# A change to a kernel

A Trainium2 kernel in Tile. Each change is traced through the code before it is run; then its result is given, and at the end why.

## The inputs

From the reference program:

~~~python
D_MODEL = 1024
BATCH = 1
SEQ = 512
DEPTH = 2
N_MIXERS = 2
N_RWKV_LAYERS = (DEPTH + 1) // 2
N_GMLP_LAYERS = DEPTH // 2
N_MEM = 256
RWKV_HEAD = 64
RWKV_HEADS = D_MODEL // RWKV_HEAD
LORA_DECAY = 64
LORA_AAA = 64
LORA_GATE = 160
GN_EPS = 64e-5
GMLP_CHUNK = 128
GMLP_WIDTH = 2 * D_MODEL
GMLP_GROUP_DIM = 128
GMLP_GROUPS = GMLP_WIDTH // GMLP_GROUP_DIM
XATTN_HEADS = 4
XATTN_HEAD_DIM = D_MODEL // XATTN_HEADS
D_FF = 2816
RMS_EPS = 1e-6
kernel_name = "rwkv7_gmlp_interleaved_macaron_memxattn"
~~~

The reference program's inputs, by name, type and shape:

~~~text
x: float32 [1, 512, 1024]
mem: float32 [1, 256, 1024]
mem_norm: float32 [1024]
mem_w_kv: float32 [1024, 2048]
ffn1_norm: float32 [2, 1024]
ffn1_w_in: float32 [2, 1024, 5632]
ffn1_w_out: float32 [2, 2816, 1024]
mix_norm: float32 [2, 1024]
xattn_norm: float32 [2, 1024]
xattn_wq: float32 [2, 1024, 1024]
xattn_wo: float32 [2, 1024, 1024]
ffn2_norm: float32 [2, 1024]
ffn2_w_in: float32 [2, 1024, 5632]
ffn2_w_out: float32 [2, 2816, 1024]
rwkv_mu: float32 [1, 6, 1024]
rwkv_w_rkv: float32 [1, 1024, 3072]
rwkv_w0: float32 [1, 1024]
rwkv_w1: float32 [1, 1024, 64]
rwkv_w2: float32 [1, 64, 1024]
rwkv_a0: float32 [1, 1024]
rwkv_a1: float32 [1, 1024, 64]
rwkv_a2: float32 [1, 64, 1024]
rwkv_g1: float32 [1, 1024, 160]
rwkv_g2: float32 [1, 160, 1024]
rwkv_k_k: float32 [1, 1024]
rwkv_k_a: float32 [1, 1024]
rwkv_r_k: float32 [1, 16, 64]
rwkv_ln_w: float32 [1, 1024]
rwkv_ln_b: float32 [1, 1024]
rwkv_w_o: float32 [1, 1024, 1024]
gmlp_w_uv: float32 [1, 1024, 4096]
gmlp_v_norm: float32 [1, 2048]
gmlp_w_s: float32 [1, 16, 128, 128]
gmlp_b_s: float32 [1, 16, 128]
gmlp_w_o: float32 [1, 2048, 1024]
final_norm: float32 [1024]
~~~

## The kernel

This version passes the check below. Parts that the changes do not touch are left out, as marked.

~~~python
import math
from contextlib import ExitStack
import numpy as np
import concourse.bass as bass
import concourse.tile as tile
from concourse import mybir
F32 = mybir.dt.float32
F32R = mybir.dt.float32r
AF = mybir.ActivationFunctionType
ALU = mybir.AluOpType
PSUM = bass.MemoryType.PSUM
DRAM = bass.MemoryType.DRAM
P = 128
C = 1024
T = 512
NT = T // P
KC = C // P
NF = 22
NMEM = 256
N_L1 = KC * 288
HID = 2048
CH = 64
NCH = T // CH
RMS_EPS = 1e-6
GN_EPS = 64e-5
DECAY = math.exp(-0.5)
MU, W0, A0, KK, KA, RK, VN = 0, 6, 7, 8, 9, 10, 11
NCOL = 13
I_ID, I_MA, I_M32, I_IND, I_SEL = 0, 128, 256, 288, 512
NCON = 640
FFN_GROUPS = (range(0, 6), range(6, 14), range(14, 22))
class Trunk:
    def __init__(self, ctx, tc, ins, out, plan):
# ... lines 34 to 38 left out
        self.const = ctx.enter_context(tc.tile_pool(name="const", bufs=1))
        self.dram = ctx.enter_context(tc.tile_pool(name="dram", bufs=1, space=DRAM))
        self.small = ctx.enter_context(tc.tile_pool(name="small", bufs=2))
        self.con = self.const.tile([P, NCON], F32, name="con")
        nc.sync.dma_start(self.con, ins["consts"])
        self.cols = self.const.tile([P, NCOL, KC], F32, name="cols")
        nc.sync.dma_start(self.cols, ins["cols"])
        self.mhalf = self.const.tile([P, 32], F32, name="mhalf")
        nc.gpsimd.memset(self.mhalf, -0.5)
        self.ident = self.con[:, I_ID : I_ID + P]
        self.kv_scr = [self.dram.tile([P, 1024], F32, name=f"kv_scr{h}") for h in range(4)]
        self.m_scr = self.dram.tile([2, P, 1024], F32, name="m_scr")
        self.mem_todo = True
        self.x_scr = self.dram.tile([NT, P, C], F32, name="x_scr")
    def pool(self, stack, name, bufs, side=None, space=None):
        kw = dict(name=name, bufs=bufs, reuse_waits="tile")
        if side:
            kw["side"] = side
        if space:
            kw["space"] = space
        return stack.enter_context(self.tc.tile_pool(**kw))
    def open_w(self, stack, raw, split):
        self.wraw = self.pool(stack, "wraw", raw)
        self.wspl = self.pool(stack, "wspl", split)
    def open_main(self, stack):
        self.psp = self.pool(stack, "psp", 8, space=PSUM)
        self.open_w(stack, 3, 5)
        self.xp = self.pool(stack, "xp", 1)
        self.actp = self.pool(stack, "actp", 2)
        self.t2 = self.pool(stack, "t2", 2)
        self.tA = self.pool(stack, "tA", 2)
        self.gp = self.pool(stack, "gp", 1)
    def psum(self):
        return self.psp.tile([P, 512], F32, tag="ps", name="ps")
    def act_tile(self, name):
        hi = self.actp.tile([P, KC, T], F32R, tag="a_hi", name=name + "_hi")
        lo = self.actp.tile([P, KC, T], F32R, tag="a_lo", name=name + "_lo")
        return hi, lo
    def split(self, hi, lo, src, eng=None):
        self.nc.scalar.copy(hi, src)
        for i in range(0, hi.shape[-1], 512) if eng is self.nc.gpsimd else ():
            s = slice(i, i + 512)
            eng.tensor_tensor(lo[:, s], src[:, s], hi[:, s].bitcast(F32), ALU.subtract)
        if eng is not self.nc.gpsimd:
            self.nc.vector.tensor_tensor(lo, src, hi.bitcast(F32), ALU.subtract)
    def wload(self, src, n=1024, eng=None):
        raw = self.wraw.tile([P, n], F32, tag="raw", name="wraw")
        self.nc.sync.dma_start(raw, src)
        hi = self.wspl.tile([P, n], F32R, tag="whi", name="whi")
        lo = self.wspl.tile([P, n], F32R, tag="wlo", name="wlo")
        self.split(hi, lo, raw, eng)
        return hi, lo
    def mm3(self, ps, l, r, start, stop):
        mm = self.nc.tensor.matmul
        mm(ps, l[0], r[0], start=start, stop=False)
        mm(ps, l[0], r[1], start=False, stop=False)
        mm(ps, l[1], r[0], start=False, stop=stop)
    def gemm_a(self, ps, w, act, n0=0, n1=T, nk=KC):
        for k in range(nk):
            self.mm3(
                ps[:, n0:n1],
                [q[:, k * P : (k + 1) * P] for q in w],
                [q[:, k, n0:n1] for q in act],
                k == 0,
                k == nk - 1,
            )
    def gemm_b(self, act, src, nch, evac, nt=NT, nbs=2, stag=0, lead=0, first=None):
        nk = 2 * nch
        for nb in range(nbs):
            ps = [self.psum() for _ in range(nt)]
            st = stag if nb == nbs - 1 else nch if lead and nb == 0 else 0
            def step(t, ch, w):
                for a in range(2):
                    k = 2 * ch + a
                    self.mm3(
                        ps[t],
                        [q[:, k, t * P : (t + 1) * P] for q in act],
                        [q[:, a * 512 : (a + 1) * 512] for q in w],
                        k == 0,
                        k == nk - 1,
                    )
# ... lines 120 to 132 left out
    def bcast_row(self, pool, row, n, tag):
        t = pool.tile([P, n], F32, tag=tag, name=tag)
        self.nc.scalar.dma_start(t, row.partition_broadcast(P))
        return t
    def sumsq(self, src, n, eps, prev=None):
        nc = self.nc
        for i in range(0, src.shape[-1], 512):
            junk = self.t2.tile([P, 512], F32, tag="t2b", name="junk")
            ss = self.small.tile([P, 1], F32, tag="ss", bufs=4, name="ss")
            nc.scalar.activation(junk, src[:, i : i + 512], AF.Square, accum_out=ss)
            ms = self.small.tile([P, 1], F32, tag="ms", bufs=8, name="ms")
            nc.vector.tensor_scalar(ms, ss, 1.0 / n, eps if prev is None else prev, ALU.mult, ALU.add)
            prev = ms
        return prev
    def rsqrt(self, ms):
        rs = self.small.tile([P, 1], F32, tag="rs", bufs=4, name="rs")
        self.nc.gpsimd.tensor_tensor(rs, ms, self.mhalf[:, 0:1], ALU.pow)
        return rs
    def rstd(self, src, n, eps):
        return self.rsqrt(self.sumsq(src, n, eps))
    def norm_t(self, src, gain, dst, ms=None, xn=None):
        nc = self.nc
        ms = self.sumsq(src, C, RMS_EPS) if ms is None else self.sumsq(src[:, 512:], C, RMS_EPS, ms)
        rs = self.rsqrt(ms)
        xn = self.tA.tile([P, 1024], F32, tag="xn", name="xn") if xn is None else xn
# ... lines 158 to 160 left out
        def transposes():
            for h in range(2):
                ps = self.psum()
                for j in range(4):
                    k = 4 * h + j
                    nc.tensor.transpose(ps[:, j * P : (j + 1) * P], xn[:, k * P : (k + 1) * P], self.ident)
                dst(h, ps.rearrange("p (k t) -> p k t", k=4))
        return transposes
    def norm_into(self, act, t, src, gain, ms=None):
        def dst(h, ps):
            sl = (slice(None), slice(4 * h, 4 * h + 4), slice(t * P, (t + 1) * P))
            self.split(act[0][sl], act[1][sl], ps)
        return self.norm_t(src, gain, dst, ms)
    def load_x(self, src):
        self.x = self.xp.tile([P, NT, C], F32, tag="x", name="x")
        for t in range(NT):
            self.nc.sync.dma_start(self.x[:, t, :], src[t])
    def begin(self, i):
# ... lines 179 to 185 left out
        if kind == "rwkv":
            self.hT = self.r1.tile([P, KC, T + 1], F32, tag="h", name="hT")
            self.nc.gpsimd.memset(self.hT[:, :, 0:1], 0.0)
            self.pre = self.r1.tile([P, N_L1 + 2 * C], F32, tag="L", name="pre")
            self.nc.scalar.dma_start(self.pre[:, :N_L1], self.ins["lora_1"])
        else:
            self.nT = self.act_tile("nT")
    def norm_next(self, i, t, ms=None):
# ... lines 194 to 196 left out
        if kind == "final":
            ms = self.sumsq(src, C, RMS_EPS) if ms is None else self.sumsq(src[:, 512:], C, RMS_EPS, ms)
            rs = self.rsqrt(ms)
            y = self.tA.tile([P, 1024], F32, tag="xn", name="y")
# ... lines 201 to 205 left out
        elif kind == "rwkv":
            nc.sync.dma_start(self.x_scr[t], src)
            def dst(h, ps):
                nc.scalar.copy(self.hT[:, 4 * h : 4 * h + 4, 1 + t * P : 1 + (t + 1) * P], ps)
            o = N_L1 + (t % 2) * C
            return self.norm_t(src, self.gain, dst, ms, self.pre[:, o : o + C])
        else:
            return self.norm_into(self.nT, t, src, self.gain, ms)
    def add_x(self, scale, final, nxt):
        def evac(t, nb, ps):
            xs = self.x[:, t, nb * 512 : (nb + 1) * 512]
            if scale == 1.0:
                self.nc.vector.tensor_tensor(xs, ps, xs, ALU.add)
            else:
                self.nc.vector.scalar_tensor_tensor(xs, ps, scale, xs, ALU.mult, ALU.add)
            if final and nb == 0:
                if t == 0:
                    self.begin(nxt)
                mss[t] = self.sumsq(xs, C, RMS_EPS)
            if final and nb == 1:
                self.defer.append(self.norm_next(nxt, t, mss[t]))
        mss = {}
        return evac
    def flush(self, n=None):
        for _ in range(len(self.defer) if n is None else n):
            self.defer.pop(0)()
    def ffn(self, l, which, nxt):
# ... lines 233 to 236 left out
        def finish(hT, j, pg, pu):
            s = self.t2.tile([P, T], F32, tag="t2a", name="silu")
            nc.scalar.activation(s, pg, AF.Silu)
            h = self.t2.tile([P, T], F32, tag="t2b", name="h")
            nc.vector.tensor_tensor(h, pu, s, ALU.mult)
            self.split(hT[0][:, j, :], hT[1][:, j, :], h)
        for gi, fs in enumerate(FFN_GROUPS):
# ... lines 244 to 269 left out
            self.gemm_b(
# ... lines 271 to 273 left out
                self.add_x(0.5, last, nxt),
                stag=len(fs) // 2 if last else 0,
            )
    def mem_prep(self):
        nc = self.nc
        self.mem_todo = False
        gain = self.tA.tile([P, C], F32, tag="xn", name="mgain")
        nc.scalar.dma_start(gain, self.ins["mem_norm"].partition_broadcast(P))
        for t in range(2):
            m = self.tA.tile([P, C], F32, tag="m", name="m")
            nc.scalar.dma_start(m, self.ins["mem"][t * P : (t + 1) * P, :])
            def dst(h, ps, t=t):
                o = self.t2.tile([P, 4, P], F32, tag="t2a", name="mo")
                nc.scalar.copy(o, ps)
                d = self.m_scr[h].rearrange("p (k t) -> p k t", k=4)
                nc.scalar.dma_start(d[:, :, t * P : (t + 1) * P], o)
            self.defer.append(self.norm_t(m, gain, dst, xn=m))
    def mem_load(self):
        mT = self.r1.tile([P, 2, KC, NMEM], F32R, tag="h", name="mT")
        for i in range(4):
            raw = self.wraw.tile([P, 512], F32, tag="raw", name="mraw")
            self.nc.sync.dma_start(raw, self.m_scr[i // 2][:, (i % 2) * 512 : (i % 2) * 512 + 512])
            self.split(*[mT[:, j, 2 * i : 2 * i + 2, :].rearrange("p k t -> p (k t)") for j in range(2)], raw)
        self.mT = mT[:, 0], mT[:, 1]
    def mem_k(self):
# ... lines 299 to 301 left out
        for i in range(2 * KC):
# ... lines 303 to 308 left out
            for k in range(4):
# ... lines 310 to 316 left out
                if k % 2 == 1:
                    yield
            if h == 1:
                o = self.mst.tile([P, NMEM], F32, tag="kst", name="kst")
                nc.scalar.copy(o, ps[:, :NMEM])
                nc.sync.dma_start(self.kv_scr[f // 2][:, (f % 2) * 256 : (f % 2) * 256 + 256], o)
    def mem_v(self):
# ... lines 324 to 326 left out
        for i in range(2 * KC):
# ... lines 328 to 333 left out
            for t in range(2):
                self.mm3(ps[t], [q[:, k, t * P : (t + 1) * P] for q in self.mT], w, k == 0, k == KC - 1)
                yield
            if k == KC - 1:
                for t in range(2):
                    for j in range(2):
                        o = self.mst.tile([P, 256], F32, tag="kst", name="vst")
                        nc.scalar.copy(o, ps[t][:, j * 256 : (j + 1) * 256])
                        nc.sync.dma_start(self.kv_scr[2 * nb + j][:, 512 + t * 256 : 768 + t * 256], o)
    def attn(self, l, nxt):
# ... lines 344 to 347 left out
        with ExitStack() as st:
# ... lines 349 to 364 left out
            def scores(h):
                kv[h] = self.wload(self.kv_scr[h])
                out = []
                for tp in range(2):
# ... lines 369 to 380 left out
                    mx = self.small.tile([P, 2], F32, tag="mx", name="mx")
                    nc.vector.tensor_reduce(mx, ps3, mybir.AxisListType.X, ALU.max)
                    nm = self.small.tile([P, 2], F32, tag="nm", name="nm")
                    nc.vector.tensor_scalar(nm, mx, -1.0 / 16.0, None, ALU.mult)
                    sm = self.small.tile([P, 2], F32, tag="sm", name="sm")
                    p = smp.tile([P, 2, NMEM], F32, tag="p", name="p")
# ... lines 387 to 395 left out
                    rc = self.small.tile([P, 2], F32, tag="rc", name="rc")
# ... lines 397 to 401 left out
            def values(h, p):
                ph = ptp.tile([P, 2, T], F32R, tag="ph", name="ph")
                pl = ptp.tile([P, 2, T], F32R, tag="pl", name="pl")
                for mc in range(2):
                    ps = self.psum()
                    for t in range(NT):
                        nc.tensor.transpose(
                            ps[:, t * P : (t + 1) * P], p[t // 2][:, t % 2, mc * P : (mc + 1) * P], self.ident
                        )
# ... lines 411 to 424 left out
            values(3, pend)
            self.gemm_b(oT, lambda nb, ch: wo[nb, ch], 4, self.add_x(1.0, True, nxt), stag=3)
    def gmlp(self, l, nxt):
        nc = self.nc
        ins = self.ins
        nT = self.nT
        with ExitStack() as st:
            vp = self.pool(st, "vp", 1)
            v = vp.tile([P, NT, HID], F32, name="v")
            ws = vp.tile([P, 16, P], F32, name="ws")
            bs = vp.tile([P, 16, P], F32, name="bs")
            nc.scalar.dma_start(ws, ins["gmlp_w_sT"])
            nc.scalar.dma_start(bs.rearrange("p g t -> p (g t)"), ins["gmlp_b_s"].partition_broadcast(P))
            nc.gpsimd.affine_select(
                ws, ws, pattern=[[0, 16], [1, P]], compare_op=ALU.is_ge, fill=0.0, base=0, channel_multiplier=-1
            )
            def evac_v(t, nb, ps):
                nc.scalar.activation(v[:, t, nb * 512 : (nb + 1) * 512], ps, AF.Gelu_apprx_tanh)
                if nb == 3:
                    rs = self.rstd(v[:, t, :], HID, RMS_EPS)
                    nc.vector.tensor_scalar(v[:, t, :], v[:, t, :], rs, None, ALU.mult)
            self.gemm_b(nT, lambda nb, ch: ins["gmlp_w_v"][nb, ch], 4, evac_v, nbs=4, lead=2)
            for half in range(2):
                us = self.act_tile("us")
                for j in range(8):
# ... lines 450 to 452 left out
                    u = self.t2.tile([P, T], F32, tag="t2a", name="u")
                    nc.scalar.activation(u, pu, AF.Gelu_apprx_tanh)
                    pv = self.psum()
                    for t in range(NT):
                        nc.tensor.matmul(
                            pv[:, t * P : (t + 1) * P],
                            v[:, t, g * P : (g + 1) * P],
                            ws[:, g, :],
                            start=True,
                            stop=True,
                        )
                    m = self.t2.tile([P, NT, P], F32, tag="t2b", name="m")
# ... lines 465 to 476 left out
                self.gemm_b(
# ... lines 478 to 480 left out
                    self.add_x(1.0, half == 1, nxt),
                    stag=4 if half == 1 else 0,
                )
    def rwkv(self, st):
        nc = self.nc
        r2 = self.pool(st, "r2", 1)
        self.AR = r2.tile([P, KC, NCH, P], F32, name="AR")
        self.BK = r2.tile([P, KC, NCH, P], F32, name="BK")
        self.D = r2.tile([P, KC, NCH], F32, name="D")
        self.bon = r2.tile([P, NT, 16], F32, name="bon")
        self.sg = r2.tile([P, T], F32, name="sg"), r2.tile([32, T], F32, name="sg2")
        self.TT = [r2.tile([P, 32, 64], F32, name="TT0"), None]
        self.ivp = self.pool(st, "ivp", 1)
        scp = self.pool(st, "scp", 2, side="right", space=PSUM)
        self.sc = lambda: scp.tile([P, 512], F32, tag="sc", name="sc")
# ... lines 496 to 499 left out
    def rwkv_in(self, st, prologue):
        nc, ins = self.nc, self.ins
        col = lambda i, ct: self.cols[:, i, ct : ct + 1]
        hT = self.hT
        AR, BK = self.AR, self.BK
        self.psp = self.pool(st, "psr", 5, space=PSUM)
        acc = self.pool(st, "acc", 1, space=PSUM)
        sc = self.sc
        tmps = ExitStack()
        tp = self.pool(tmps, "tp", 2)
        mm = nc.tensor.matmul
        act = nc.scalar.activation
        omu = self.const.tile([P, 6, KC], F32, name="omu")
        nc.vector.tensor_scalar(omu, self.cols[:, 0:6, :], -1.0, 1.0, ALU.mult, ALU.add)
        oka = self.const.tile([P, KC], F32, name="oka")
        nc.vector.tensor_scalar(oka, self.cols[:, KA, :], -1.0, 1.0, ALU.mult, ALU.add)
        nkk = self.const.tile([P, KC], F32, name="nkk")
        nc.vector.tensor_scalar(nkk, self.cols[:, KK, :], -1.0, None, ALU.mult)
        ind = self.const.tile([P, 224], F32R, name="ind")
        nc.vector.tensor_copy(ind, self.con[:, I_IND : I_IND + 224])
        sel = self.const.tile([P, P], F32R, name="sel")
        nc.vector.tensor_copy(sel, self.con[:, I_SEL : I_SEL + P])
        c3 = lambda ap: ap.rearrange("p (c t) -> p c t", c=NCH)
        halves = (slice(0, 64), slice(64, 128))
        def xmix(m, ct):
            t1 = tp.tile([P, T], F32, tag="xm1", name="xm1")
            act(t1, hT[:, ct, 0:T], AF.Identity, scale=col(MU + m, ct))
            xm = tp.tile([P, T], F32, tag="xm2", name="xm2")
            nc.vector.scalar_tensor_tensor(
                xm, hT[:, ct, 1 : T + 1], omu[:, m, ct : ct + 1], t1, ALU.mult, ALU.add
            )
            return xm
        ep_ = self.pool(tmps, "ep_", 1)
        def tmp(tag, dt=F32):
            return ep_.tile([P, T + 1], dt, tag=tag, name=tag, bufs=1 + (tag[0] == "s"))
        with ExitStack() as sl:
            lp = self.pool(sl, "lora", 1)
            lx = self.pool(sl, "lx", 6)
            scm, twa = tmp("fe")[:, :T], tmp("em")[:, :T]
            nc.gpsimd.memset(scm, 1.0)
            nc.gpsimd.memset(c3(scm)[:, :, 0:1], 0.0)
            w2 = lp.tile([P, C], F32, name="w2")
            nc.scalar.dma_start(w2, ins["lora_2"])
            w2s = [lp.tile([P, C], F32R, name=f"w2{i}") for i in range(2)]
            self.split(*w2s, w2)
            tws = [lp.tile([P, T], F32R, name=f"tw{i}") for i in range(2)]
            w1 = self.pre[:, :N_L1].rearrange("p (k m) -> p k m", k=KC)
            pwa, pg, pg2 = [self.psum() for _ in range(3)]
            for half in range(2):
                s = slice(256 * half, 256 * half + 256)
                for ct in range(KC):
                    f = dict(start=ct == 0, stop=ct == KC - 1)
                    h = hT[:, ct, 256 * half + 1 : 256 * half + 257]
                    dx = lx.tile([P, 256], F32, tag="dx", bufs=3, name="dx")
                    nc.gpsimd.tensor_tensor(dx, hT[:, ct, s], h, ALU.subtract)
                    xw, xa, xg = [lx.tile([P, 256], F32, tag="xm", name="xm") for _ in range(3)]
                    for m, z in ((1, xw), (4, xa), (5, xg)):
                        nc.vector.scalar_tensor_tensor(z, dx, col(MU + m, ct), h, ALU.mult, ALU.add)
                    mm(pwa[0:64, s], w1[:, ct, 0:64], xw, **f)
                    mm(pwa[64:128, s], w1[:, ct, 64:128], xa, **f)
                    mm(pg[0:64, s], w1[:, ct, 128:192], xg, **f)
                    mm(pg[64:128, s], w1[:, ct, 192:256], xg, **f)
                    mm(pg2[0:32, s], w1[:, ct, 256:288], xg, **f)
                self.flush()
            act(twa[0:64], pwa[0:64, :], AF.Tanh)
            nc.vector.tensor_copy(twa[64:128], pwa[64:128, :])
            self.split(*tws, twa)
            sg, sg2 = self.sg
            act(sg, pg, AF.Sigmoid)
            act(sg2, pg2[:32, :], AF.Sigmoid)
            L = self.r1.tile([P, KC, T], F32, tag="L", name="L")
            for ct in range(KC):
                cs = slice(ct * P, ct * P + P)
                ps = self.psum()
                self.mm3(ps, [z[0:64, cs] for z in w2s], [z[0:64] for z in tws], True, True)
                s = lx.tile([P, T], F32, tag="s", bufs=2, name="s")
                act(s, ps, AF.Sigmoid, bias=col(W0, ct))
                nc.vector.tensor_tensor_scan(L[:, ct, :], scm, s, 0.0, ALU.mult, ALU.add)
                ps = self.psum()
                self.mm3(ps, [z[64:128, cs] for z in w2s], [z[64:128] for z in tws], True, True)
                act(AR[:, ct, :, 64:128], c3(ps), AF.Sigmoid, bias=col(A0, ct))
            act(self.D, L.rearrange("p k (c t) -> p k c t", c=NCH)[:, :, :, CH - 1], AF.Exp, scale=-DECAY)
        xsp = self.pool(st, "xsp", 8, side="right")
        queue, inv = [], [self.inverse(0), self.inverse(1)]
        now = [0]
        ready, ahead = [False, False], list(range(8))
        def pump(n=1):
            for _ in range(n):
                while queue:
                    if next(queue[0], 1) is None:
                        break
                    queue.pop(0)
            if inv[0] is not None:
                if ready[0] and now[0] >= 0 and next(inv[0], 1) is not None:
                    inv[0] = None
            elif inv[1] is not None and ready[1] and (ahead or self.ttp):
                ahead[:1] = []
                if next(inv[1], 1) is not None:
                    inv[1] = None
        def headsums(ps, parts, eng):
            vs, hs = {}, {}
            for i in range(6):
                if i < 4:
                    vs[i] = parts(i)
                if 0 <= i - 2 < 4:
                    l = ind[:, 32 * (5 - i) : 32 * (5 - i) + P]
                    for j, z in enumerate(hs.pop(i - 2)):
                        mm(ps, l, z, start=i == 2 and j == 0, stop=i == 5 and j == 1)
                if 0 <= i - 1 < 4:
                    hs[i - 1] = tmp("sh", F32R)[:, :T], tmp("sl", F32R)[:, :T]
                    self.split(*hs[i - 1], vs.pop(i - 1), eng)
                yield
        def post_k(nb):
            pn = acc.tile([P, 512], F32, tag="acc", name="pn")
            def part(i):
                ct = 4 * nb + i
                raw, a = AR[:, ct, :, 0:64], AR[:, ct, :, 64:128]
                sq = tmp("sq")[:, :T]
                act(c3(sq), raw, AF.Square, scale=col(KK, ct))
                fe, em = tmp("fe")[:, :T], tmp("em")[:, :T]
                act(em, L[:, ct, :], AF.Exp, scale=DECAY)
                act(c3(fe), a, AF.Identity, scale=col(KA, ct), bias=oka[:, ct : ct + 1])
                nc.vector.tensor_tensor(fe, fe, em, ALU.mult)
                nc.gpsimd.tensor_tensor(a, a, c3(em), ALU.mult)
                for par, rows in enumerate(halves):
                    ko = 64 - 64 * par
                    eng = nc.gpsimd if par else nc.vector
                    eng.tensor_tensor(BK[rows, ct, :, ko : ko + 64], raw[rows], c3(fe[rows]), ALU.mult)
                return sq
            yield from headsums(pn, part, nc.vector)
            n1 = tmp("sq")[:, :T]
            nc.vector.tensor_scalar(n1, pn, 1e-24, None, ALU.max)
            n2 = tmp("fe")[:, :T]
            nc.vector.transpose(n2, n1)
            n3 = tmp("em")[:, :T]
            nc.gpsimd.memset(n3, 0.0)
            b3 = lambda ap: ap.rearrange("p (b h) -> p b h", b=16)[:, :, 0:2]
            yield
            act(b3(n2), b3(n2), AF.Sqrt)
            nc.vector.reciprocal(b3(n3), b3(n2))
            yield
            n4 = tmp("sq")[:, :T]
            nc.vector.transpose(n4, n3)
            ih = tmp("sh", F32R)[:, :T]
            il = tmp("sl", F32R)[:, :T]
            self.split(ih, il, n4)
            yield
            yield
            for i in range(4):
                ct = 4 * nb + i
                rs = slice(32 * i, 32 * i + 32)
                ps = sc()
                mm(ps, sel[rs], ih[rs], start=True, stop=False)
                mm(ps, sel[rs], il[rs], start=False, stop=True)
                ep = tmp("em")
                act(ep[:, 1:], L[:, ct, :], AF.Exp, scale=-DECAY)
                nc.gpsimd.memset(c3(ep[:, 0:T])[:, :, 0:1], 1.0)
                kn = tmp("fe")[:, :T]
                raw, a = AR[:, ct, :, 0:64], AR[:, ct, :, 64:128]
                nc.vector.scalar_tensor_tensor(c3(kn), raw, nkk[:, ct : ct + 1], c3(ps), ALU.mult, ALU.mult)
                nc.gpsimd.tensor_tensor(raw, c3(kn), c3(ep[:, 0:T]), ALU.mult)
                for par, rows in enumerate(halves):
                    bo = 64 * par
                    nc.vector.scalar_tensor_tensor(
                        BK[rows, ct, :, bo : bo + 64], a[rows], -1.0, c3(kn[rows]), ALU.mult, ALU.mult
                    )
                yield
            ready[nb] = True
        def post_r(nb):
            pb = acc.tile([P, 512], F32, tag="acc", name="pb")
            def part(i):
                ct = 4 * nb + i
                ep = tmp("em")[:, :T]
                act(ep, L[:, ct, :], AF.Exp, scale=-DECAY)
                r = AR[:, ct, :, 64:128]
                nc.vector.tensor_tensor(r, r, c3(ep), ALU.mult)
                q = tmp("sq")[:, :T]
                for par, rows in enumerate(halves):
                    ko = 64 - 64 * par
                    nc.vector.scalar_tensor_tensor(
                        c3(q[rows]),
                        r[rows],
                        self.cols[rows, RK, ct : ct + 1],
                        BK[rows, ct, :, ko : ko + 64],
                        ALU.mult,
                        ALU.mult,
                    )
                return q
            yield from headsums(pb, part, nc.gpsimd)
            bs = tmp("sq")[:, :T]
            nc.vector.tensor_copy(bs, pb)
            yield
            ps = sc()
            for t in range(NT):
                nc.tensor.transpose(ps[:, t * P : (t + 1) * P], bs[:, t * P : (t + 1) * P], self.ident)
            nc.vector.tensor_copy(
                self.bon[:, :, 8 * nb : 8 * nb + 8].rearrange("p t (i h) -> p t i h", i=4),
                ps.rearrange("p (t i h) -> p t i h", t=NT, i=4)[:, :, :, 0:2],
            )
        def evac_k(nb, f, ps):
            nc.scalar.copy(AR[:, 4 * nb + f, :, 0:64], c3(ps))
            if f == 3:
                queue.append(post_k(nb))
        def evac_r(nb, f, ps):
            if f == 0:
                while not ready[nb]:
                    pump()
            nc.scalar.copy(AR[:, 4 * nb + f, :, 64:128], c3(ps))
            if f == 3:
                queue.append(post_r(nb))
        def evac_v(nb, t, ps):
            if nb == 0 and t == 0:
                while queue:
                    pump()
                tmps.close()
                self.v = self.r1.tile([P, NT, C], F32, tag="L", name="v")
            nc.scalar.copy(self.v[:, t, nb * 512 : (nb + 1) * 512], ps)
            if nb == 0 and t == 3:
                queue.append(prologue())
        projs = ((2, 1, evac_k), (0, 0, evac_r), (3, 2, evac_v))
        steps = [(p, nb, k) for p in range(3) for nb in range(2) for k in range(KC)]
        xs, ws = {}, {}
        def prepare(i):
            if i >= len(steps):
                return
            p, nb, k = steps[i]
            m, wi, _ = projs[p]
            ws[i] = self.wload(ins["rwkv_w_rkv"][wi, nb, k // 2][:, (k % 2) * 512 : (k % 2) * 512 + 512], 512, nc.gpsimd if p == 2 or (p == 1 and k % 9 == 1) else nc.vector)
            if nb == 0:
                xm = xmix(m, k)
                xh = xsp.tile([P, 2, T], F32R, tag="xs", name="xs")
                nc.scalar.copy(xh[:, 0], xm)
                nc.gpsimd.tensor_tensor(xh[:, 1], xm, xh[:, 0].bitcast(F32), ALU.subtract)
                xs[p, k] = xh[:, 0], xh[:, 1]
        prepare(0)
        prepare(1)
        for i, (p, nb, k) in enumerate(steps):
            if k == 0:
                ps = [self.psum() for _ in range(4)]
            x, w = xs[p, k], ws.pop(i)
            for f in range(4):
                fs = slice(f * P, (f + 1) * P)
                if p == 2:
                    self.mm3(ps[f], [z[:, fs] for z in x], w, k == 0, k == KC - 1)
                else:
                    self.mm3(ps[f], [z[:, fs] for z in w], x, k == 0, k == KC - 1)
            prepare(i + 2)
            now[0] = i
            pump()
            pump()
            if k == KC - 1:
                for f in range(4):
                    projs[p][2](nb, f, ps[f])
        while queue or inv[0] is not None:
            pump()
        return inv[1] or iter(())
    def inverse(self, q):
        nc = self.nc
        AR, BK, ivp = self.AR, self.BK, self.ivp
        sc = lambda: self.sc()
        rows = (slice(0, 64), slice(64, 128))
        m32 = self.con[:, I_M32 : I_M32 + 32]
        MD = ivp.tile([P, 32, 32], F32, tag="MD", name="MD")
        LT = ivp.tile([P, 32, 32], F32, tag="LT", name="LT")
        for k in range(4):
            ct = 4 * q + k
            ps = sc().rearrange("p (h t) -> p h t", h=8)
            for c in range(NCH):
                for par in range(2):
                    r0 = 64 * par
                    nc.tensor.matmul(
                        ps[r0 : r0 + 32, c, :],
                        BK[rows[par], ct, c, r0 : r0 + 32],
                        AR[rows[par], ct, c, 0:64],
                        start=True,
                        stop=True,
                    )
                    nc.tensor.matmul(
                        ps[r0 + 32 : r0 + 64, c, 0:32],
                        BK[rows[par], ct, c, r0 + 32 : r0 + 64],
                        AR[rows[par], ct, c, 32:64],
                        start=True,
                        stop=True,
                    )
            hs = slice(8 * k, 8 * k + 8)
            nc.vector.tensor_tensor(
                MD[:, hs, :], ps[:, :, 0:32], m32.unsqueeze(1).to_broadcast([P, 8, 32]), ALU.mult
            )
            for r0 in (0, 64):
                nc.scalar.copy(LT[r0 : r0 + 32, hs, :], ps[r0 : r0 + 32, :, 32:64])
            yield
        M2 = ivp.tile([P, 32, 32], F32, tag="M2", name="M2")
        nc.vector.transpose(M2, MD.rearrange("p h t -> p t h"))
        X = ivp.tile([P, 32, 32], F32, tag="X", name="X")
        nc.gpsimd.memset(X, 0.0)
        nc.gpsimd.memset(X.rearrange("p t s -> p (t s)")[:, 0:1024:33], 1.0)
        nc.vector.tensor_copy(X[:, 1:32, 0:1], M2[:, 1:32, 0:1])
        work = 0
        for s in range(1, 31):
            n = 31 - s
            tmp = ivp.tile([P, 256], F32, tag="tmp", name="tmp")
            tv = tmp[:, : n * (s + 1)].rearrange("p (t j) -> p t j", t=n)
            nc.vector.tensor_tensor(
                tv,
                M2[:, s + 1 : 32, s : s + 1].to_broadcast([P, n, s + 1]),
                X[:, s : s + 1, 0 : s + 1].to_broadcast([P, n, s + 1]),
                ALU.mult,
            )
            xs = X[:, s + 1 : 32, 0 : s + 1]
            nc.vector.tensor_tensor(xs, xs, tv, ALU.add)
            work += n * (s + 1) + 64
            if work > 380:
                work = 0
                yield
        if self.TT[q] is None:
            self.TT[q] = self.ttp.tile([P, 32, 64], F32, name="TT1")
        TT = self.TT[q]
        A2 = ivp.tile([P, 32, 32], F32, tag="MD", name="A2")
        H = ivp.tile([P, 32, 32], F32, tag="M2", name="H")
        nc.vector.transpose(A2.rearrange("p h s -> p s h"), X.rearrange("p t s -> p s t"))
        yield
        XT = ivp.tile([P, 32, 32], F32, tag="M2", name="XT")
        nc.vector.transpose(XT.rearrange("p h t -> p t h"), X)
        yield
        for r0 in (0, 64):
            r1 = r0 + 32
            nc.scalar.copy(TT[r0 : r0 + 32, :, 0:32], XT[r0 : r0 + 32])
            nc.scalar.copy(TT[r1 : r1 + 32, :, 32:64], XT[r1 : r1 + 32])
            nc.gpsimd.memset(TT[r1 : r1 + 32, :, 0:32], 0.0)
        yield
        for step in range(2):
            for b in range(4):
                ps = sc().rearrange("p (h t) -> p h t", h=16)
                hs = slice(8 * b, 8 * b + 8)
                for h in range(8 * b, 8 * b + 8):
                    for r0 in (0, 64):
                        r1 = r0 + 32
                        if step == 0:
                            o, l, r = ps[r1 : r1 + 32, h % 8, :], LT[r0:r1, h, :], A2[r0:r1, h, :]
                        else:
                            o, l, r = ps[r0:r1, h % 8, :], H[r1 : r1 + 32, h, :], TT[r1 : r1 + 32, h, 32:64]
                        nc.tensor.matmul(o, l, r, start=True, stop=True)
                for r0 in (0, 64):
                    r1 = r0 + 32
                    if step == 0:
                        nc.scalar.copy(H[r1 : r1 + 32, hs, :], ps[r1 : r1 + 32, 0:8])
                    else:
                        nc.scalar.copy(TT[r0:r1, hs, 32:64], ps[r0:r1, 0:8])
                yield
    def rwkv_scan(self, st):
        nc, ins = self.nc, self.ins
        AR, BK, D = self.AR, self.BK, self.D
        sg, sg2 = self.sg
        sc = self.sc
        rows = (slice(0, 64), slice(64, 128))
        mm = nc.tensor.matmul
        cof = lambda q: slice(4 * q, 4 * q + 4)
        def load_par(q):
            p4 = c1.tile([P, 4, 512], F32, tag="par", name="par")
            hs = slice(512 * q, 512 * q + 512)
            for i, k in enumerate(("rwkv_ln_w", "rwkv_ln_b")):
                nc.scalar.dma_start(p4[:, i], ins[k][hs].partition_broadcast(P))
            nc.scalar.dma_start(p4[:, 2], ins["rwkv_g2"][0:P, hs])
            nc.scalar.dma_start(p4[:32, 3], ins["rwkv_g2"][P:160, hs])
            return p4
        def load_v(n):
            q, c = divmod(n, NCH)
            t, tr = c // 2, slice((c % 2) * 64, (c % 2) * 64 + 64)
            SV = cps[n % 2].tile([P, 2, 4, 64], F32, tag="SV", name="SV")
            AV = cps[n % 2].tile([P, 2, 4, 64], F32, tag="AV", name="AV")
            vv = self.v[tr, t, 512 * q : 512 * q + 512].rearrange("p (k a i) -> p a k i", k=4, a=2)
            for par in range(2):
                nc.sync.dma_start(SV[rows[1 - par], par], vv[:, par])
                nc.sync.dma_start(AV[rows[1 - par], par], vv[:, par])
                if c == 0:
                    nc.gpsimd.memset(SV[rows[par], par], 0.0)
            return SV, AV
        def new_m(n):
            return cps[n % 2].tile([P, 2, 4, P], F32, tag="M", name="M")
        def score(n, M, par):
            q, c = divmod(n, NCH)
            ps = sc().rearrange("p (k j) -> p k j", k=4)
            for i in range(4):
                ct = 4 * q + i
                mm(ps[:, i], BK[rows[par], ct, c, :], AR[rows[par], ct, c, :], start=True, stop=True)
            mA = self.con[:, I_MA : I_MA + P].unsqueeze(1).to_broadcast([P, 4, P])
            nc.vector.tensor_tensor(M[:, par], ps, mA, ALU.mult)
            nc.scalar.copy(M[rows[par], par, :, 0:64], AR[rows[par], cof(q), c, 0:64])
            nc.scalar.copy(rz[n % 2][rows[par], par], AR[rows[par], cof(q), c, 64:128])
        def decayed(n):
            q, c = divmod(n, NCH)
            b = BK[:, cof(q), c, :]
            nc.gpsimd.tensor_tensor(b, b, D[:, cof(q), c : c + 1].to_broadcast([P, 4, P]), ALU.mult)
        def turned(n):
            q, c = divmod(n, NCH)
            ps = sc()
            for i in range(4):
                nc.tensor.transpose(ps[:, i * P : (i + 1) * P], BK[:, 4 * q + i, c, :], self.ident)
            BT = cps[n % 2].tile([P, 4, P], F32, tag="BT", name="BT")
            nc.scalar.copy(BT.rearrange("p k j -> p (k j)"), ps)
            return BT
        def gate(t, q, p4):
            lnw, lnb, g2a, g2b = [p4[:, i] for i in range(4)]
            hs = slice(512 * q, 512 * q + 512)
            v = self.v[:, t, hs]
            v3 = v.rearrange("p (h i) -> p h i", h=8)
            nc.gpsimd.tensor_tensor(
                v3, v3, self.bon[:, t, 8 * q : 8 * q + 8].unsqueeze(2).to_broadcast([P, 8, 64]), ALU.mult
            )
            nc.gpsimd.tensor_tensor(v, v, lnb, ALU.add)
            yield
            ps = sc()
            mm(ps, sg[:, t * P : (t + 1) * P], g2a, start=True, stop=False)
            mm(ps, sg2[:, t * P : (t + 1) * P], g2b[:32], start=False, stop=True)
            yield
            gw = c1.tile([P, 512], F32, tag="gw", name="gw")
            nc.vector.tensor_tensor(gw, ps, lnw, ALU.mult)
            nc.vector.tensor_tensor(v, v, ps, ALU.mult)
            gws[t, q] = gw
        def epilogue(t, q, py):
            y3 = py.rearrange("p (h i) -> p h i", h=8)
            bc = lambda ap: ap.unsqueeze(2).to_broadcast([P, 8, 64])
            small = lambda tag: self.small.tile([P, 8], F32, tag=tag, name=tag)
# ... lines 923 to 926 left out
            nc.vector.tensor_scalar(mn, s1, 1.0 / 64, None, ALU.mult)
            yield
            f = c1.tile([P, 512], F32, tag="yc", name="yc")
            yc = f.rearrange("p (h i) -> p h i", h=8)
            nc.vector.tensor_tensor(yc, y3, bc(mn), ALU.subtract)
            sq = c1.tile([P, 512], F32, tag="sq", name="sq")
            nc.scalar.activation(sq, f, AF.Square)
            yield
            s2 = small("g3")
            nc.vector.tensor_reduce(s2, sq.rearrange("p (h i) -> p h i", h=8), mybir.AxisListType.X, ALU.add)
            vr = small("g4")
            nc.vector.tensor_scalar(vr, s2, 1.0 / 64, GN_EPS, ALU.mult, ALU.add)
            rs = small("g5")
            nc.gpsimd.tensor_tensor(rs, vr, self.mhalf[:, 0:8], ALU.pow)
            nc.vector.tensor_tensor(f, f, gws.pop((t, q)), ALU.mult)
            yield
            nc.vector.tensor_tensor(yc, yc, bc(rs), ALU.mult)
            nc.vector.tensor_tensor(v, v, f, ALU.add)
        def prologue():
            nonlocal cur, M, BT
            new_set()
            yield
            cur = load_v(0)
            M = new_m(0)
            yield
            score(0, M, 0)
            yield
            score(0, M, 1)
            decayed(0)
            yield
            self.mem_load()
            yield
            BT = turned(0)
            yield
        def new_set():
            cps.append(self.pool(st, f"cp{len(cps)}", 1))
            rz.append(cps[-1].tile([P, 2, 4, 64], F32, name="rz"))
            nc.gpsimd.memset(rz[-1], 0.0)
        cps, rz = [], []
        cur = M = BT = None
# ... lines 967 to 976 left out
        def sm():
            return smp.tile([P, 2, 64], F32, tag="sm", name="sm")
        fill = self.mem_k()
        side, gates, gws = [], [], {}
        def pump():
            for s in side, gates:
                if s and next(s[0], 1) is not None:
                    s.pop(0)
            next(inv1, None)
        p4 = load_par(0)
        S0D = None
        py = None
        for n in range(2 * NCH):
# ... lines 990 to 997 left out
            SV, AV = cur
            tt = self.TT[q]
            nx = None if end else load_v(n + 1)
            nm = None if end else new_m(n + 1)
            es = []
            for s in range(2):
                p1 = sm()
                for i in range(2):
                    for par in range(2):
                        k = 2 * s + i
                        mm(p1[rows[par], i, :], M[:, par, k, 0:64], SV[:, par, k, :], start=True, stop=True)
                e1 = cq.tile([P, 2, 64], F32, tag="e1", bufs=3, name="e1")
                if s:
                    nc.scalar.copy(e1, p1)
                else:
                    nc.vector.tensor_copy(e1, p1)
                es.append(e1)
# ... lines 1015 to 1018 left out
            for s in range(2):
                p2 = sm()
                for i in range(2):
                    for par in range(2):
                        r = rows[par]
                        mm(p2[r, i, :], tt[r, (2 * s + i) * NCH + c, :], es[s][r, i, :], start=True, stop=True)
                cs = slice(2 * s, 2 * s + 2)
                nc.vector.tensor_copy(AV[rows[0], 0, cs, :], p2[rows[0]])
                nc.scalar.copy(AV[rows[1], 1, cs, :], p2[rows[1]])
            if not end:
                score(n + 1, nm, 1)
# ... lines 1030 to 1033 left out
            if not last:
                S1D = cq.tile([P, 4, 64], F32, tag="S0D", name="S0D")
                for s in range(2):
                    cs = slice(2 * s, 2 * s + 2)
                    p3 = sm()
                    for i in range(2):
                        for par in range(2):
                            k = 2 * s + i
                            mm(
                                p3[rows[par], i, :],
                                BT[:, k, 64 * par : 64 * par + 64],
                                AV[:, par, k, :],
                                start=True,
                                stop=True,
                            )
                    for par in range(2):
                        r = rows[par]
                        dst = nx[0][r, par, cs, :]
                        if S0D is None:
                            nc.vector.tensor_copy(dst, p3[r])
                        else:
                            nc.vector.tensor_tensor(dst, p3[r], S0D[r, cs, :], ALU.add)
                if c + 2 < NCH:
                    for par in range(2):
                        r = rows[par]
                        nc.gpsimd.tensor_tensor(
                            S1D[r],
                            nx[0][r, par],
# ... lines 1062 to 1064 left out
                S0D = S1D
            else:
                S0D = None
            next(fill, None)
            pump()
            if c % 2 == 0:
                gates.append(gate(c // 2, q, p4))
                py = yp.tile([P, 512], F32, tag="y", name="y")
            t0 = (c % 2) * 64
            for i in range(4):
                for par in range(2):
                    o = py[t0 : t0 + 64, (2 * i + par) * 64 : (2 * i + par) * 64 + 64]
                    mm(o, rz[n % 2][:, par, i, :], SV[:, par, i, :], start=True, stop=False)
                    mm(o, M[:, par, i, 64:128], AV[:, par, i, :], start=False, stop=True)
            if c % 2 == 1:
                side.append(epilogue(c // 2, q, py))
# ... lines 1081 to 1084 left out
            if not end and c + 2 != NCH:
                BT = turned(n + 1)
# ... lines 1087 to 1093 left out
    def rwkv_out(self, nxt):
        nc = self.nc
        yT = self.act_tile("yT")
        def turn(t):
            def go():
                for h in range(2):
                    ps = self.psum()
                    for j in range(4):
                        k = 4 * h + j
                        nc.tensor.transpose(ps[:, j * P : (j + 1) * P], self.v[:, t, k * P : (k + 1) * P], self.ident)
                    sl = (slice(None), slice(4 * h, 4 * h + 4), slice(t * P, (t + 1) * P))
                    self.split(yT[0][sl], yT[1][sl], ps.rearrange("p (k t) -> p k t", k=4))
            return go
        self.defer = [turn(t) for t in range(NT)]
        self.flush(2)
        self.gemm_b(
            yT,
            lambda nb, ch: self.ins["rwkv_w_o"][nb, ch],
            4,
            self.add_x(1.0, True, nxt),
            stag=4,
            lead=1,
# ... lines 1116 to 1146 left out
PLAN = [
# ... lines 1148 to 1157 left out
def _consts():
    p = np.arange(P)[:, None]
    c = np.zeros((P, NCON), np.float32)
    c[:, I_ID : I_ID + P] = np.eye(P)
    t = np.arange(64)[None, :]
    c[:, I_MA : I_MA + 64] = (p % 64) < t
    c[:, I_MA + 64 : I_MA + 128] = (p % 64) <= t
    c[:, I_M32 : I_M32 + 32] = (p % 32) < t[:, :32]
    for par in range(2):
        c[64 * par : 64 * par + 64, I_IND + 96 + par] = 1
        c[par::32, I_SEL + 64 * par : I_SEL + 64 * par + 64] = 1
    return c
# ... lines 1170 to 1172 left out
    def a_type(w):
        k, n = w.shape[-2] // P, w.shape[-1] // P
        w = w.reshape(*w.shape[:-2], k, P, n, P)
        d = w.ndim
        w = w.transpose(*range(d - 4), d - 2, d - 3, d - 4, d - 1)
        return cc(w.reshape(*w.shape[:-2], k * P))
    def b_type(w):
        k, n = w.shape[-2] // 256, w.shape[-1] // 512
        w = w.reshape(*w.shape[:-2], k, 2, P, n, 512)
        d = w.ndim
        w = w.transpose(*range(d - 5), d - 2, d - 5, d - 3, d - 4, d - 1)
        return cc(w.reshape(*w.shape[:-2], 1024))
# ... lines 1185 to 1232 left out
def build(tc, ins, out, plan=PLAN):
    with ExitStack() as ctx:
        Trunk(ctx, tc, ins, out, plan).run()
def kernel(**inputs):
# ... lines 1237 to 1240 left out
    for name, a in _layout(inputs).items():
        arrays[f"in_{name}_dram"] = a
        args[name] = nc.dram_tensor(
            f"in_{name}_dram", a.shape, mybir.dt.from_np(a.dtype), kind="ExternalInput"
        ).ap()
    out = nc.dram_tensor("out_0_dram", (T, C), F32, kind="ExternalOutput").ap()
# ... lines 1247 to 1251 left out
~~~

## The check

Each version is built for the chip and then run in the instruction-level simulator with its race detector on. The run must end, and the outputs must be finite and agree with the reference within bounds. A version can fail by a data race, a semaphore race, a deadlock, NaN or inf, wrong values, a read of memory that it has not written, or a refusal by the build. The simulator fills memory that was never written with NaN and refuses most reads of bytes that still belong to an earlier tile. Tile gives a tile its slot at its first write; tiles of one tag take their slots in the order in which the code first writes them, while other ready work may be reordered; a deadlock over slots is found when the kernel is built.

## Change 1, to the kernel above

~~~diff
--- before.py
+++ after.py
@@ -619,7 +619,7 @@
                 fe, em = tmp("fe")[:, :T], tmp("em")[:, :T]
                 act(em, L[:, ct, :], AF.Exp, scale=DECAY)
                 act(c3(fe), a, AF.Identity, scale=col(KA, ct), bias=oka[:, ct : ct + 1])
-                nc.vector.tensor_tensor(fe, fe, em, ALU.mult)
+                (nc.gpsimd if nb else nc.vector).tensor_tensor(fe, fe, em, ALU.mult)
                 nc.gpsimd.tensor_tensor(a, a, c3(em), ALU.mult)
                 for par, rows in enumerate(halves):
                     ko = 64 - 64 * par
@@ -672,7 +672,7 @@
                 ep = tmp("em")[:, :T]
                 act(ep, L[:, ct, :], AF.Exp, scale=-DECAY)
                 r = AR[:, ct, :, 64:128]
-                nc.vector.tensor_tensor(r, r, c3(ep), ALU.mult)
+                nc.gpsimd.tensor_tensor(r, r, c3(ep), ALU.mult)
                 q = tmp("sq")[:, :T]
                 for par, rows in enumerate(halves):
                     ko = 64 - 64 * par
@@ -765,22 +765,17 @@
             ct = 4 * q + k
             ps = sc().rearrange("p (h t) -> p h t", h=8)
             for c in range(NCH):
-                for par in range(2):
-                    r0 = 64 * par
-                    nc.tensor.matmul(
-                        ps[r0 : r0 + 32, c, :],
-                        BK[rows[par], ct, c, r0 : r0 + 32],
-                        AR[rows[par], ct, c, 0:64],
-                        start=True,
-                        stop=True,
-                    )
-                    nc.tensor.matmul(
-                        ps[r0 + 32 : r0 + 64, c, 0:32],
-                        BK[rows[par], ct, c, r0 + 32 : r0 + 64],
-                        AR[rows[par], ct, c, 32:64],
-                        start=True,
-                        stop=True,
-                    )
+                for o, n in ((0, 64), (32, 32)):
+                    for r0, r in zip((o, o + 64), rows):
+                        nc.tensor.matmul(
+                            ps[r0 : r0 + 32, c, 0:n],
+                            BK[r, ct, c, r0 : r0 + 32],
+                            AR[r, ct, c, 64 - n : 64],
+                            start=True,
+                            stop=True,
+                        )
+                if c == 3:
+                    yield
             hs = slice(8 * k, 8 * k + 8)
             nc.vector.tensor_tensor(
                 MD[:, hs, :], ps[:, :, 0:32], m32.unsqueeze(1).to_broadcast([P, 8, 32]), ALU.mult
~~~

### Trace

1. Hunks in order.
   - `post_k.part`: `fe * em` goes to GpSimd when `nb` is 1. It touches tags `fe` and `em`, SBUF, [128, 512] F32.
   - `post_r.part`: `r * ep` goes to GpSimd. It touches `AR[:, ct, :, 64:128]` and tag `em`.
   - `inverse`, first loop: the four matmuls per `c` are reordered and re-indexed (`AR`, `BK`, one `sc` bank).
   - `inverse`: a `yield` is added at `c == 3`, so the `sc` tile `ps` stays half written across a yield. The number of generator steps changes.

2. Hunk 1, operands. `fe` and `em` are SBUF slices of `ep_` tiles, written by `act(c3(fe), ...)` and `act(em, ...)` just before. GpSimd may multiply SBUF tensors. The next readers are `a * c3(em)` on GpSimd and the two BK products, one on Vector and one on GpSimd. All go through tiles, so Tile records fe's new writer and gives the Vector product a wait. On GpSimd each core works on its own 16 partitions, and the BK product with `rows` 64:128 reads and writes those same partitions. Nothing crosses between cores.

3. Hunk 1, slots. `fe` and `em` have one slot each. Could a later `tmp("em")` overtake the GpSimd read? The new tile's first write waits for the release of the old one, and the release depends on all accessors, the GpSimd product among them. That product waits only for earlier ScalarE work, so there is no cycle.

4. Hunk 2. `r` is `AR[:, ct, :, 64:128]`, a [128, 8, 64] view, and `c3(ep)` is [128, 8, 64]. No operand is in PSUM: `evac_r` has already copied PSUM into AR with `nc.scalar.copy`. The in-place write covers the same elements as its input. The `q` products on Vector then read `r[rows]` as a tracked dependency. `inverse` reads only columns 0:64 of AR, disjoint from this write. The following `self.split(..., eng)` in `headsums` uses GpSimd for `pb`; it depends on `q` of an earlier part, which depends on an earlier `r`. Program order agrees with the dependencies.

5. Hunk 3, indices. For `(o, n) = (0, 64)`, r0 is 0 with rows 0:64, then 64 with rows 64:128. The output is `ps[r0:r0+32, c, 0:64]` and the right operand is `AR[r, ct, c, 0:64]`. For `(32, 32)`, r0 is 32 then 96, the output is `ps[..., c, 0:32]` and the right operand is `AR[..., 32:64]`. The left operand is `BK[r, ct, c, r0:r0+32]`. These are the removed block's four products: r0 of 0, 32, 64 and 96 with lower rows for the first two. No local is clobbered, since `n` is set again in the `s` loop.

6. Do adjacent matmuls from different row tiles now collide in a bank? Quadrants 0 and 1 are written only from rows 0:64, quadrants 2 and 3 only from rows 64:128. The measured collision in the Trainium skill's PSUM page is for different row tiles into one bank × quadrant. The same page also quotes a vendor warning per bank, and the old order already put par 0 beside par 1 (r0 32, then 64) in this bank. By quadrant the new order stays apart. Each product has `start=True, stop=True` and no accumulation, so cleared bits lose nothing.

7. Reads of `ps`: `ps[:, :, 0:32]` covers all quadrants and all 8 values of c, all written by then. `ps[r0:r0+32, :, 32:64]` for r0 0 and 64 was written by the n = 64 products. No unwritten element is read.

8. The added yield. Pool `scp` has 2 slots for tag `sc`. With `ps` half written in slot A, one other `sc` tile can use slot B, but a second held at the same time would find no free slot before the Tensor instructions that finish `ps`. How many `sc()` calls fall in the gap? That needs a pump count.

9. `post_k` yields 6 (headsums) + 1 + 1 + 2 + 4 = 14 times, and its 15th `next` sets `ready`. `post_k(0)` is queued after i = 7. With two pumps per i, the 15th is the first pump of i = 15. That pump also runs inverse(0) step 1, and the earlier `sc` tiles of `post_k(0)` are complete. Steps 3 to 8 of inverse(0) run over i = 16..18, beside `post_k(1)` steps 1..6. Those are headsums, which use `acc` and no `sc`. The `sc` steps 11..14 of `post_k(1)` come at i = 21 and 22, beside inverse steps 13..16, which hold no bank.

10. Length of inverse: 4 × 2 = 8 yields in the k loop. The s loop yields after s = 3, 5, 7, 9, 11, 13, 15, 17, 19, 21, 23, 25 and 28 (at s = 27 work is 375, under the limit), making 13. Then 3 and 8. That is 32 yields, ended by the 33rd `next`. Step 33 of inverse(0) is the first pump of i = 31. The final `sc` use of `post_r(0)` (its 8th step, i = 27 second pump) meets step 26, which opens and drains its own bank within the step.

11. inverse(1) starts at the second pump of i = 31, `ready[1]` being set at i = 23. Steps 2..8 run from i = 32 to the first pump of i = 35. `ahead` has 8 entries, so 8 steps are allowed, and the k loop needs exactly 8: it ends on its full yield. `post_r(1)` is queued after i = 31, and its only `sc()` is in step 8, the second pump of i = 35. No foreign `sc` lands in any gap, and no half bank is carried into the prologue or the scan, where `score` and `turned` use many. Had `ahead` been 7, the last half would have leaked.

12. Work after `ahead` is empty: 25 `next` calls remain, against 29 - 8 = 21 before. `tt = self.TT[q]` needs TT[1] complete at n = 8. If `ttp` becomes available only in the scan, 25 calls must fall in 8 iterations or be drained at the change of q. The printed iteration shows one `pump()`; the other calls or a drain would be in left-out lines (967-976, 990-997, 1015-1018, 1030-1033, 1081-1084, 1087-1093). This cannot be settled from the printed lines. `next(inv1, None)` tolerates early exhaustion and shows no fixed count.

13. The `ivp` tags of inverse(1), `MD` and `LT`, are first written after inverse(0) has ended, so the single slots turn over in program order. `tmp` and `M2` are unchanged. No pool grows.

14. Weighing. No printed line gives a certain fault. The riskiest new access is the `sc` bank held over the mid-loop yield. It closes by the count in steps 9 to 11, with `ahead` in `list(range(8))` matching the eight k-loop steps. What stays open is whether the four extra later steps of inverse(1) finish before n = 8, which hidden lines decide. The forecast is that the version should pass.

Verdict before the run: it passes the check (chance of passing: 86 in 100).

### Result

The version passed the check.

## Why change 1 passed

A near version produced NaN or inf:

~~~text
NonfiniteError: tmp_4026 has 4 nonfinite elements, 0.01220703125%
~~~

From that version to this one:

~~~diff
--- before.py
+++ after.py
@@ -766,7 +766,13 @@
             ps = sc().rearrange("p (h t) -> p h t", h=8)
             for c in range(NCH):
-                for r in rows:
-                    b = BK[r, ct, c, r.start : r.stop]
-                    nc.tensor.matmul(ps[r, c, :], b, AR[r, ct, c, 0:64], start=True, stop=True)
+                for o, n in ((0, 64), (32, 32)):
+                    for r0, r in zip((o, o + 64), rows):
+                        nc.tensor.matmul(
+                            ps[r0 : r0 + 32, c, 0:n],
+                            BK[r, ct, c, r0 : r0 + 32],
+                            AR[r, ct, c, 64 - n : 64],
+                            start=True,
+                            stop=True,
+                        )
                 if c == 3:
                     yield
~~~

The easiest place to break is which 32 columns of the product each 32-partition strip of `ps` holds. `MD` takes `ps[:, :, 0:32]` on all 128 partitions and multiplies by `m32`, so the upper strips (r0 32 and 96) must hold the second diagonal block. `AR[r, ct, c, 64 - n : 64]` with n = 32 reads columns 32:64 and `ps[r0 : r0 + 32, c, 0:n]` puts them in columns 0:32. With n = 64 it reads 0:64, giving the first diagonal block and the block that `LT` copies.

The near version wrote `ps[r, c, :]` from `AR[r, ct, c, 0:64]`. Its second diagonal block sat in columns 32:64, which nothing reads in those strips. `MD` got the product of the later BK columns with the earlier AR columns, a block that the inverse must not use. The recurrence multiplies and adds such entries over 30 values of s, and likely overflows.

The message fits: 4 elements at 0.01220703125% means 32768 elements, the size of `tmp = ivp.tile([P, 256], ...)`. The rule comes from the code: the output column range must match what `MD` and `LT` read. The split bank also survives the yield: no other `sc()` falls inside any gap.

The trace in hindsight. The forecast was right. Step 5 decided it: it checks that the r0 32 and 96 products read `AR[..., 32:64]` into columns 0:32, the very point where the near version fails. Step 7 adds that nothing reads an unwritten column. Step 2 holds a false claim. Step 2 says that nothing crosses between the GpSimd cores. The cores are counted from the start partition of the operand, so for `nb` of 1 the `fe` product over 128 partitions and the BK product over rows 64:128 put the same partitions on different cores. The second reads `fe` bytes that another core wrote, which on the chip needs a wait between the two GpSimd instructions. Both products go through tiles, so Tile sees to that wait. The counts in the other steps hold. Recounted: 14 yields in `post_k`, 32 in `inverse` (8 + 13 + 3 + 8), the 33rd call at the first pump of i = 31, eight early steps of inverse(1) ending at the first pump of i = 35, and 25 calls left against 21. Step 14 ranked the held bank as the riskiest access; the near version keeps the same yield, and its message points to the block placement. Step 12 rested on left-out lines; the pass settles that TT[1] is ready in time under the check.

To carry over. When matmuls that fill one PSUM tile are merged, split or re-indexed, match each strip's output columns to the operand columns that its later reader expects. If a yield is added while the tile is half written, also count the other allocations of that tag inside the gap.
